# A change to a kernel

A Trainium2 kernel in raw Bass for eight cores. Each change is traced through the code before it is run; then its result is given, and at the end why.

## The inputs

From the reference program:

~~~python
D_MODEL = 1024
BATCH = 16
SEQ = 256
DEPTH = 1
DEC_BATCH = 8
DEC_SEQ = 1024
PAST_LEN = 512
GRID_W = 64
N_DIFF_HEADS = 6
DIFF_HEAD_DIM = 64
DIFF_V_DIM = 2 * DIFF_HEAD_DIM
N_FOURIER_HEADS = 4
FOURIER_HEAD_DIM = 64
D_FOURIER = N_FOURIER_HEADS * FOURIER_HEAD_DIM
D_ATTN = N_DIFF_HEADS * DIFF_V_DIM
D_MIX = D_FOURIER + D_ATTN
D_QK = N_DIFF_HEADS * 2 * DIFF_HEAD_DIM
D_IN = D_FOURIER + 2 * D_QK + D_ATTN
D_FF = 2816
CONV_W = 3
ROPE_THETA = 10000.0
EPS = 1e-6
Q_BLOCK = 128
def setup_inputs(seed: int = 0) -> dict:
    key = jax.random.key(seed)
    ks = jax.random.split(key, 26)
    f32 = jnp.float32
    def nrm(k, shape, s):
        return jax.random.normal(k, shape, f32) * s
    return {
        'x_prompt': nrm(ks[0], (BATCH, SEQ, D_MODEL), 1.0),
        'x_sample': nrm(ks[1], (DEC_BATCH, DEC_SEQ, D_MODEL), 1.0),
        'cache_k': nrm(ks[2], (DEC_BATCH, DEPTH, N_DIFF_HEADS, PAST_LEN, 2, DIFF_HEAD_DIM), 1.0),
        'cache_v': nrm(ks[3], (DEC_BATCH, DEPTH, N_DIFF_HEADS, PAST_LEN, DIFF_V_DIM), 1.0),
        'c': nrm(ks[4], (DEC_BATCH, D_MODEL), 1.0),
        'c_ctx': nrm(ks[5], (D_MODEL,), 1.0),
        'norm1_g': 1.0 + nrm(ks[6], (DEPTH, D_MODEL), 0.02),
        'norm2_g': 1.0 + nrm(ks[7], (DEPTH, D_MODEL), 0.02),
        'w_ada': nrm(ks[8], (DEPTH, D_MODEL, 6 * D_MODEL), 0.5 * D_MODEL ** -0.5),
        'b_ada': nrm(ks[9], (DEPTH, 6 * D_MODEL), 0.02),
        'w_in': nrm(ks[10], (DEPTH, D_MODEL, D_IN), D_MODEL ** -0.5),
        'q_norm_g': 1.0 + nrm(ks[11], (DEPTH, DIFF_HEAD_DIM), 0.02),
        'k_norm_g': 1.0 + nrm(ks[12], (DEPTH, DIFF_HEAD_DIM), 0.02),
        'lam_q1': nrm(ks[13], (DEPTH, DIFF_HEAD_DIM), 0.1),
        'lam_k1': nrm(ks[14], (DEPTH, DIFF_HEAD_DIM), 0.1),
        'lam_q2': nrm(ks[15], (DEPTH, DIFF_HEAD_DIM), 0.1),
        'lam_k2': nrm(ks[16], (DEPTH, DIFF_HEAD_DIM), 0.1),
        'subln_g': 1.0 + nrm(ks[17], (DEPTH, DIFF_V_DIM), 0.02),
        'w_out': nrm(ks[18], (DEPTH, D_MIX, D_MODEL), D_MIX ** -0.5),
        'w_gate': nrm(ks[19], (DEPTH, D_MODEL, D_FF), D_MODEL ** -0.5),
        'w_up': nrm(ks[20], (DEPTH, D_MODEL, D_FF), D_MODEL ** -0.5),
        'conv_w': nrm(ks[21], (DEPTH, CONV_W, D_FF), CONV_W ** -0.5),
        'conv_b': nrm(ks[22], (DEPTH, D_FF), 0.02),
        'w_down': nrm(ks[23], (DEPTH, D_FF, D_MODEL), D_FF ** -0.5),
    }
~~~

## The kernel

This version passes the check below. Parts that the changes do not touch are left out, as marked.

~~~python
import numpy as np
import ml_dtypes
import concourse.bass as bass
import concourse.mybir as mybir
from concourse.bass_utils import run_bass_kernel_spmd
from contextlib import ExitStack
F32 = mybir.dt.float32
BF16 = mybir.dt.bfloat16
AF = mybir.ActivationFunctionType
ALU = mybir.AluOpType
D = 1024
H = 6
DFF = 2816
NFC = DFF // 128
EPS = 1e-6
LAM_INIT = 0.8 - 0.6 * 1.0
NCORES = 8
NTOK = 1536
NV = 171
V_BADA, V_N1, V_N2, V_CS, V_CC, V_CW, V_CB, V_QG, V_KG, V_SG = 0, 48, 56, 64, 72, 80, 146, 168, 169, 170
def build_nc():
    nc = bass.Bass("TRN2", target_bir_lowering=False)
    def din(name, shape, dt=F32):
        return nc.dram_tensor(name, list(shape), dt, kind="ExternalInput").ap()
    def dout(name, shape, dt=F32):
        return nc.dram_tensor(name, list(shape), dt, kind="ExternalOutput").ap()
# ... lines 27 to 46 left out
    with es:
        def sb(name, shape, dt=F32):
            return es.enter_context(nc.sbuf_tensor(name, list(shape), dt))
        def sem(name):
            return es.enter_context(nc.semaphore(name))
        ps_all = es.enter_context(nc.psum_tensor("ps_all", [128, 4096], F32))
        def bank(i, n=512, off=0):
            return ps_all[:, i * 512 + off: i * 512 + off + n]
# ... lines 55 to 61 left out
        lam_t = sb("lam_t", [128, 8])
        epsc = sb("epsc", [128, 1])
        tmp16 = sb("tmp16", [128, 3, 16])
        dftc = sb("dftc", [128, 1026], BF16)[:]
# ... lines 66 to 69 left out
        ARENA_BYTES = R0 + 131456
        arena = sb("arena", [128, ARENA_BYTES // 4])
        def carve(off, shape, dt=F32):
            n = 1
            for s_ in shape[1:]:
                n *= s_
            if dt == F32:
                assert off + 4 * n <= ARENA_BYTES
                ap = arena[:, off // 4: off // 4 + n]
            else:
                assert off + 2 * n <= ARENA_BYTES
                ap = arena[:, off // 4: off // 4 + n // 2].bitcast(BF16)
            if len(shape) == 3:
                ap = ap.rearrange("p (a b) -> p a b", a=shape[1])
            elif len(shape) == 4:
                ap = ap.rearrange("p (a b c) -> p a b c", a=shape[1], b=shape[2])
            return ap
# ... lines 87 to 105 left out
        bS = carve(R0 + 110880, [128, 512])
        win_slots = [carve(o_, [128, 8, 512], BF16) for o_ in (R0 + 61728, R0 + 69920, R0 + 78112, 0, 8192)]
        sq_r = [carve(R0 + 86304 + i * 1024, [128, 512], BF16) for i in range(2)]
        qnb_r = [carve(R0 + 88352 + i * 1024, [128, 512], BF16) for i in range(2)]
        ln_r = [carve(R0 + 90400 + i * 2048, [128, 512]) for i in range(2)]
        qn_r = [carve(R0 + 94496 + i * 2048, [128, 512]) for i in range(2)]
        t1_r = [carve(R0 + 98592 + i * 2048, [128, 512]) for i in range(2)]
        t2_b = carve(R0 + 129408, [128, 512])
        ropeT = carve(R0 + 102688, [128, 2, 1024])
        cosT, sinT = ropeT[:, 0, :], ropeT[:, 1, :]
        vst_r = [carve(R0 + 113024 + i * 3072, [128, 768]) for i in range(2)]
        kst_r = [carve(R0 + 119168 + i * 2048, [128, 512]) for i in range(2)]
        kT_cache = carve(R0 + 123264, [128, 6, 512], BF16)
        V_cache = carve(R0 + 61728, [128, 4, 6, 130], BF16)
        NE = 8
        E_r = [carve(R0 + 67968 + i * 2048, [128, 2, 512], BF16) for i in range(NE)]
        oS = R0 + 67968 + NE * 2048
        OS = [carve(oS + i * 4128, [128, 8, 129]) for i in range(2)]
        wsq = [carve(oS + i * 4128, [128, 4, 128]) for i in range(2)]
        oS += 2 * 4128
        w_r = [carve(oS + i * 2048, [128, 4, 128]) for i in range(2)]
        oS += 2 * 2048
        on_r = [carve(oS + i * 1024, [128, 4, 128], BF16) for i in range(2)]
        oS += 2 * 1024
        rz = [carve(oS + i * 128, [128, 8]) for i in range(2)]
        rho = [carve(oS + i * 128 + 32, [128, 4]) for i in range(2)]
        rsq = [carve(oS + i * 128 + 48, [128, 4]) for i in range(2)]
        ssq = [carve(oS + i * 128 + 64, [128, 4]) for i in range(2)]
        vv = [carve(oS + i * 128 + 80, [128, 4]) for i in range(2)]
        rs = [carve(oS + i * 128 + 96, [128, 4]) for i in range(2)]
        tsc = [carve(oS + i * 128 + 112, [128, 4]) for i in range(2)]
        oS += 256
        xn2e = carve(oS, [128, 512])
        oS += 2048
        rstd2 = [carve(oS, [128, 512]), carve(R0 + 129408, [128, 512]), carve(R0 + 34080, [128, 512])]
        oS += 2048
        assert oS <= R0 + 104736
        wout = carve(R0 + 104736, [128, 8, D], BF16)
        wa1 = [carve(R0 + o_, [128, 8, 256], BF16) for o_ in (104736, 108832, 113024, 117120)]
        NX = 3
        wgx = [carve(R0 + 12480 + f * 4096, [128, 8, 128], BF16) for f in range(NX)]
        wux = [carve(R0 + 12480 + f * 4096 + 2048, [128, 8, 128], BF16) for f in range(NX)]
        sq2e = [carve(R0 + o_, [128, 512], BF16) for o_ in [24768 + k * 1024 for k in range(6)] + [121120, 122144]]
        sq2 = [carve(R0 + 31008 + i * 1024, [128, 512], BF16) for i in range(3)]
        xn2 = [carve(R0 + 36128 + i * 2048, [128, 512]) for i in range(3)]
        uT = carve(R0, [128, NFC, NTOK], BF16)
        NGU = 6
        t1x_r = [carve(R0 + 42272 + i * 2048, [128, 512]) for i in range(3)]
        t1f = [carve(R0 + 67584 + i * 6144, [128, NTOK]) for i in range(2)]
        wg_r = [carve(R0 + 79872 + i * 4096, [128, 8, 128], BF16) for i in range(NGU)]
        wu_r = [carve(R0 + 79872 + i * 4096 + 2048, [128, 8, 128], BF16) for i in range(NGU)]
        wd_off = [104448, 110080, 115712, 121344, 79872 + 4096, 79872 + 9728, 79872 + 15360, 104448]
        wd = [carve(R0 + o_, [128, NFC, 128], BF16) for o_ in wd_off]
        neglam = lam_t[:, 5:6]
        sgs = lam_t[:, 6:7]
        d_vec, d_cbf, d_lamb = [sem("d_" + n) for n in ("vec", "cbf", "lamb")]
        d_x = [[sem("d_x%d_%d" % (i, q)) for q in range(4)] for i in range(3)]
        d_wa0 = [sem("d_wa0_%d" % i) for i in range(8)]
        d_wa1 = [sem("d_wa1_%d" % i) for i in range(4)]
        d_win = [sem("d_win%d" % i) for i in range(5)]
        d_win0b, d_win1b = sem("d_win0b"), sem("d_win1b")
# ... lines 167 to 189 left out
        f_rz, f_rho, f_rsq, f_w, f_sq = sem("f_rz"), sem("f_rho"), sem("f_rsq"), sem("f_w"), sem("f_sq")
        f_ss, f_vv, f_ln, f_rs, f_t = sem("f_ss"), sem("f_vv"), sem("f_ln"), sem("f_rs"), sem("f_t")
        f_on, f_tr, f_ok = sem("f_on"), sem("f_tr"), sem("f_ok")
        op_mm, x1_ok, sq2_ok, ss2_mm = sem("op_mm"), sem("x1_ok"), sem("sq2_ok"), sem("ss2_mm")
# ... lines 194 to 203 left out
        NU = len(order)
        xf_no = [sum(1 for m, b in order[:u] if m < 2) for u in range(NU)]
        qk_no = [sum(1 for m, b in order[:u] if m >= 2) for u in range(NU)]
        rope_no = [sum(1 for m, b in order[:u] if m >= 2 and b < 2) for u in range(NU)]
        def unit(t):
            return order[t] + (t,) if 0 <= t < NU else (0, 0, -1)
        def is_qk(t):
            return 0 <= t < NU and order[t][0] >= 2
        def is_rope(t):
            return is_qk(t) and order[t][1] < 2
        def last_unit(g):
            return max(u for u in range(NU) if order[u][0] // 4 == g)
        def kst_unit(hh):
            return order.index((8 + hh, 2))
        pj_banks = (2, 4, 0, 1)
        first_unit = [min(u for u in range(NU) if order[u][1] == b) for b in n1_blocks]
        h_dve = [(0, 2, 3, 5, 6), (0, 2, 3, 5, 6), tuple(range(8))]
        h_act = [(1, 4, 7), (1, 4, 7), ()]
        def h_count(parts, i, k):
            return sum(len(p) for p in parts[:i]) + sum(1 for c_ in parts[i] if c_ <= k)
        def ss1_bank(i):
            return (0, 1, 6)[i]
        sq1_at = [(2, 0, 5), (2, 1, 6), (2, 2, 7), (2, 3, 7)]
        rstd1_at = {8: 2}
        xn1_at = {8: (2, 0, 1), 9: (2, 1, 2), 10: (2, 2, 3), 11: (2, 3, 4)}
        T_UH, T_U, T_POS, T_PR = 18, 19, (24, 26), 28
        T_V = (16, 17, 18, 23, 25, 27, 30, 32, 34, 36, 39, 42)
        T_END = NU + 2
        v_order = (8, 9, 0, 1, 10, 11) + tuple(range(2, 8))
        v_no = [v_order.index(i) for i in range(12)]
        f2 = [(fc, p_) for p_ in range(2) for fc in range(2)]
        groups = []
        for hh in range(H):
            groups.append(("p", hh, 1024))
            groups.append(("s", hh, 0))
        for hh in range(H):
            groups.append(("s", hh, 512))
        NG = len(groups)
        aun = []
        for gi, (kind, hh, q0) in enumerate(groups):
            nt = 12 if kind == "s" else 2
            for ti in range(nt):
                aun.append((gi, ti, ti == 0, ti == nt - 1))
        NA = len(aun)
        NP = NA // 2
        pairs = [(0, 1), (2, 3)]
        p_end = [max(u for u in range(NA) if aun[u][0] == g) // 2 + 1 for g in range(NG)]
        p_last = max(g for g in range(NG) if groups[g][0] == "p")
        q0_last = max(g for g in range(NG) if groups[g][2] == 0)
        handover = set(p + 1 for p in p_end)
        ln_at = [min(2 * p_end[g] + 8, NA - 1) for g in range(NG)]
        def slot(p):
            return (p, 0 if p in handover else 1)
        ada_at = [slot(p) for p in (5, 8, 9, 10, 14, 15, 16, 18, 21, 22, 23, 25, 28, 29, 30, 32)]
        tr_at = [slot(p_end[g] + 5) for g in range(q0_last)] + [(49, 0), (55, 0), (61, 0), (67, 0), (73, 0), (78, 1)]
        op_at = [[(p, 1 if p == first and first != 43 else slot(p)[1]) for p in (first, first + 1, first + 2)]
                 for first in (43, 46, 49, 52, 55, 58, 61, 64)]
        ss_at = [(69, 1), (70, 1), (71, 1)]
        b7_users = [u for t_, u in sorted(
            [(ada_at[n], ("ada", n)) for n in range(16)] + [(tr_at[g], ("tr", g)) for g in range(NG - 1)]
            + [(op_at[j][0], ("op", j)) for j in range(8)] + [(ss_at[0], ("ss", 0))])]
        b7_users.append(("tr", NG - 1))
        b7_before = {b7_users[i]: b7_users[i - 1] for i in range(1, len(b7_users))}
        def done(at):
            return at[0] + (0.9 if at[1] else 0.4)
        blocks = (2, 0, 1)
        u_p = max(u for u in range(NA) if groups[aun[u][0]][0] == "p")
        def combine_key(g):
            return p_end[g] + (1.57 if p_end[g] + 1 in p_end else 0.6)
        fin_order = sorted([(p_end[g] + 0.55, "ev", g) for g in range(NG)]
                           + [(combine_key(g), "w", g) for g in range(NG)]
                           + [(p_end[g] + 3.3, "ss", g) for g in range(NG - 1)]
                           + [(p_end[g] + 4.75, "on", g) for g in range(NG - 1)]
                           + [(done(tr_at[g]), "mix", g) for g in range(NG - 1)]
                           + [(done(ada_at[n]), "ada", n) for n in range(16)]
                           + [(done(ada_at[15]) + 0.05, "g2", 0)]
                           + [(done(op_at[j][2]), "x1", j) for j in range(8)]
                           + [(ss_at[2][0] + 1.7 + 0.8 * k, "h2", k) for k in range(8)])
        pool_order = sorted([(combine_key(g) + 0.9, "sq", g) for g in range(NG)]
                            + [(done(ada_at[n - 4]) + 0.02, "wa", n) for n in range(4, 16)]
                            + [(done(ada_at[15]) + 0.02, "wout", 0)]
                            + [(p_end[p_last] + 1 + f, "gux", f) for f in range(NX)])
        def k_tile(g, ti, p_):
            kind, hh, q0 = groups[g]
            if kind == "p":
                return kT_p[:, hh, 256 * p_ + ti * 128: 256 * p_ + (ti + 1) * 128]
            if ti >= 8:
                return kT_cache[:, hh, (ti - 8) * 128:(ti - 7) * 128]
            return kT_s[:, hh, ti * 128:(ti + 1) * 128]
        def q_cols(g, c0, n):
            kind, hh, q0 = groups[g]
            if kind == "p":
                return qT_p[:, hh, c0:c0 + n]
            return qT_s[:, hh, q0 + c0:q0 + c0 + n]
        def v_tile(g, ti, qb):
            kind, hh, q0 = groups[g]
            if kind == "p":
                return V_own[:, 8 + 2 * (qb // 2) + ti, hh, 0:129]
            if ti >= 8:
                return V_cache[:, ti - 8, hh, 0:129]
            return V_own[:, ti, hh, 0:129]
        def o_region(r):
            o0 = (4 + r // 3) * 512 + (r % 3) * 129
            return ps_all[:, o0:o0 + 129]
        def mixed(k, b):
            return (foT[:, k] if k < 2 else mixT[:, k])[:, b * 512:(b + 1) * 512]
        def ffn_bank(f, i):
            return (6 * f + i) % 8
        def tail_bank(i, m):
            return (0, 1, 2)[m % 3] if i == 1 else (4, 5, 6)[m % 3]
        def early_bank(f, i):
            return ((2, 5), (0, 3), (1, 4))[f][i]
        def done_g(f):
            return 3 * f - min(f, NX)
        def done_cv(f):
            return 4 * f - 2 * min(f, NX)
        def nblk(f):
            return 2 if f < NX else 3
        def wg(f):
            return wgx[f] if f < NX else wg_r[(f - NX) % NGU]
        def wu(f):
            return wux[f] if f < NX else wu_r[(f - NX) % NGU]
        def down_bank(j):
            return (6 * NFC + j) % 8
        def t1x(f):
            return t1x_r[f]
        def halves(ap, a, e):
            return ap.rearrange("p (s t) -> p s t", s=2)[:, :, a:e]
        def taps(ap, a, e):
            return ap[:, 1024:1536].rearrange("p (s t) -> p s t", s=2)[:, :, a:e]
        def pe_program(h):
            def ada_part(j, slots, landed, bk):
                for qq in range(4):
                    h.wait_ge(landed[qq], 16)
                    for c2 in range(2):
                        c = 2 * qq + c2
                        for k in range(8):
                            ins = h.matmul(bank(bk, 2, 2 * c), slots[qq][:, k, c2 * 128:(c2 + 1) * 128], sT[:, k, :], start=(k == 0), stop=(k == 7))
                    ins.then_inc(ada_mm, 1)
            def sumsq1(i, q):
                if i == 2:
                    h.wait_ge(ada_ev, 2)
                h.wait_ge(sq1_ok, 4 * i + q + 1)
                for k in (2 * q, 2 * q + 1):
                    ins = h.matmul(bank(ss1_bank(i)), ones_bf, sq1[:, k, :], start=(k == 0), stop=(k == 7))
                ins.then_inc(ss1_mm, 1)
# ... lines 350 to 356 left out
            def project(u):
                m, b = order[u]
                g, mc = m // 4, m % 4
                h.wait_ge(d_win[g], 16)
                if g == 0 and mc < 2:
                    h.wait_ge(d_win0b, 16)
                if g == 1 and mc >= 2:
                    h.wait_ge(d_win1b, 16)
                if u == 0:
                    h.wait_ge(ln1_ok, 2)
                if u >= 4 and order[u - 4][0] < 2:
                    h.wait_ge(xf_cp, xf_no[u - 4] + 1)
                if u >= 4 and order[u - 4][0] >= 2:
                    h.wait_ge(qn_ok, qk_no[u - 4] + 1)
                for k in range(8):
# ... lines 372 to 380 left out
            def mean_square(u):
                v = qk_no[u]
                h.wait_ge(sq_ok, v + 1)
                if v > 0:
                    h.wait_ge(ln_ok, v)
                h.matmul(bank(3), blk64, sq_r[v % 2], start=True, stop=True).then_inc(ms_mm, 1)
            def rotate(u):
                w = rope_no[u]
                h.wait_ge(cast_ok, w + 1)
                if w > 0:
                    h.wait_ge(t2_ok, w)
                h.matmul(bank(5), perm, qnb_r[w % 2], start=True, stop=True).then_inc(rot_mm, 1)
            def fourier_halves():
                h.wait_ge(d_dftc, 16)
                h.wait_ge(xf_cp, 6)
                h.wait_ge(xh_ok, 2)
                h.wait_ge(xr_ok, 1)
                h.wait_ge(v_eva, 2)
                for fc in range(2):
                    ins = h.matmul(ps_all[0:1, 6 * 512 + fc * 128:6 * 512 + fc * 128 + 128], xh[:, fc:fc + 1], dftc[:, 0:128], start=True, stop=True)
                ins.then_inc(uh_mm, 1)
            def fourier_channels(i):
# ... lines 403 to 405 left out
                if i == 1:
                    h.wait_ge(v_evd, 3)
                if i >= 2 and i % 2 == 0:
                    h.wait_ge(fu_eva, i // 2)
                if i >= 2 and i % 2 == 1:
                    h.wait_ge(fu_evd, i // 2)
                for fc in range(2):
# ... lines 413 to 433 left out
            def fourier_prompt(n):
# ... lines 435 to 444 left out
                for jl in range(2):
                    for cs in range(2):
                        ins = h.matmul(bank(6 + n % 2, 256), u_tok[:, 4 + 2 * p_ + jl, fc * 256 + cs * 128: fc * 256 + cs * 128 + 128],
                                       dftp[:, jl, cs * 256: cs * 256 + 256], start=(jl == 0 and cs == 0), stop=(jl == 1 and cs == 1))
                ins.then_inc(f2_mm, 1)
            def values(n):
# ... lines 451 to 474 left out
            for t in range(T_END):
                if t < NU:
                    project(t)
                if t >= NU and t in T_V:
                    values(T_V.index(t))
                for i, q, t_ in sq1_at:
# ... lines 481 to 493 left out
                if T_PR <= t < T_PR + 2:
                    fourier_prompt(2 * (t - T_PR))
                    fourier_prompt(2 * (t - T_PR) + 1)
                if t < NU and t in T_V:
                    values(T_V.index(t))
            def bank7_free(user):
                kind, n = b7_before.get(user, ("none", 0))
                if kind == "tr":
                    h.wait_ge(f_ok, n + 1)
                if kind == "ada":
                    h.wait_ge(ada_ev, 2 + n + 1)
                if kind == "op":
                    h.wait_ge(x1_ok, n + 1)
                if kind == "ss":
                    h.wait_ge(ln2_ok, n + 1)
            def ada_quarter(n):
                bank7_free(("ada", n))
                h.wait_ge(d_wa1[n % 4], 16 * (n // 4 + 1))
                for c2 in range(2):
                    for k in range(8):
                        ins = h.matmul(bank(7, 2, 2 * c2), wa1[n % 4][:, k, c2 * 128:(c2 + 1) * 128], sT[:, k, :], start=(k == 0), stop=(k == 7))
                ins.then_inc(ada_mm, 1)
            def out_proj(j, part):
                b, m = 2, j
                if part == 0:
                    bank7_free(("op", j))
                    h.wait_ge(f_ok, p_last + 1)
                    h.wait_ge(d_wout, 16)
                for k in ((0, 1, 2), (3, 4, 5), (6, 7))[part]:
                    ins = h.matmul(bank(7), wout[:, k, m * 128:(m + 1) * 128], mixed(k, b), start=(k == 0), stop=(k == 7))
                if part == 2:
                    ins.then_inc(op_mm, 1)
            def sumsq2_all(part):
                if part == 0:
                    bank7_free(("ss", 0))
                    h.wait_ge(sq2_ok, 8)
                for k in ((0, 1, 2), (3, 4, 5), (6, 7))[part]:
                    ins = h.matmul(bank(7), ones_bf, sq2e[k], start=(k == 0), stop=(k == 7))
                if part == 2:
                    ins.then_inc(ss2_mm, 1)
            def transposes(g):
                h.wait_ge(f_on, g + 1)
                bank7_free(("tr", g))
                for qb in range(4):
                    ins = h.matmul(bank(7, 128, qb * 128), on_r[g % 2][:, qb, :], ident, start=True, stop=True)
                ins.then_inc(f_tr, 1)
# ... lines 540 to 561 left out
            def weighted_values(u):
                g, ti, first, last = aun[u]
                E = E_r[u % NE]
# ... lines 565 to 574 left out
                for r in range(8):
# ... lines 576 to 578 left out
                    ins = h.matmul(o_region(r), E[:, r // 4, qb * 128:(qb + 1) * 128], v_tile(g, ti, qb),
                                   start=first and r % 3 == 0, stop=last, skip_group_check=True)
                    if last and r in (2, 5):
                        ins.then_inc(o_mm, 1)
                ins.then_inc(av_mm, 1)
            def early_gate(f):
                if f == 0:
                    h.wait_ge(h2_d, 8)
                h.wait_ge(d_gux[f], 32)
                for k in range(8):
                    ins = h.matmul(bank(early_bank(f, 0)), wgx[f][:, k, :], hT[:, k, 1024:1536], start=(k == 0), stop=(k == 7))
                ins.then_inc(gx_mm, 1)
            def early_up(f):
                if f == 0:
                    h.wait_ge(x1_ok, 24)
                for k in range(8):
                    ins = h.matmul(bank(early_bank(f, 1)), wux[f][:, k, :], hT[:, k, 1024:1536], start=(k == 0), stop=(k == 7))
                ins.then_inc(ux_mm, 1)
            def visitors(at):
                if at in tr_at:
                    transposes(tr_at.index(at))
                if at in ada_at:
                    ada_quarter(ada_at.index(at))
                for j in range(8):
                    if at in op_at[j]:
                        out_proj(j, op_at[j].index(at))
                if at in ss_at:
                    sumsq2_all(ss_at.index(at))
# ... lines 607 to 615 left out
            def sumsq2(i, m):
                h.wait_ge(sq2_ok, 8 * i + m + 1)
                h.matmul(bank((7, 3, 7)[i]), ones_bf, sq2[(8 * (i - 1) + m) % 3], start=(m == 0), stop=(m == 7)).then_inc(ss2_mm, 1)
            def out_proj_unit(i, m):
                b = blocks[i]
                if m >= 3:
                    h.wait_ge(x1_ok, 8 * i + m - 2)
                for k in range(8):
                    ins = h.matmul(bank(tail_bank(i, m)), wout[:, k, m * 128:(m + 1) * 128], mixed(k, b),
                                   start=(k == 0), stop=(k == 7))
                ins.then_inc(op_mm, 1)
                if m >= 2:
                    sumsq2(i, m - 2)
            h.wait_ge(f_ok, q0_last + 1)
            h.wait_ge(e_ok, NA)
            for m in range(8):
                out_proj_unit(1, m)
                if m == 5:
                    transposes(NG - 1)
            h.wait_ge(o_ev, 3 * NG)
            h.wait_ge(f_ok, NG)
            for m in range(8):
                out_proj_unit(2, m)
                if m < 2:
                    sumsq2(1, 6 + m)
            def gate_block(f, b):
                if f >= NX:
                    h.wait_ge(d_gu[(f - NX) % NGU], 32 * ((f - NX) // NGU + 1))
                if f == 1 and b == 0:
                    h.wait_ge(h2_d, 12)
                    h.wait_ge(h2_a, 4)
                if f == 1 and b == 1:
                    h.wait_ge(ln2_ok, 3)
                if f == 0:
                    h.wait_ge(cvx_ok, (4, 6)[b])
                if b == 2:
                    h.wait_ge(cv_ok, done_cv(f))
                elif f >= 2:
                    h.wait_ge(uT_ok, done_g(f - 2) + (b + 2 if f - 2 >= NX else 2))
                for k in range(8):
                    if f == 1 and b == 1:
                        if k % 2 == 0:
                            h.wait_ge(h2_d, 12 + k // 2 + 1)
# ... lines 659 to 662 left out
            def up_block(f, b):
                if f == 0:
                    h.wait_ge(uTx_ok, (2, 3)[b])
                if b < 2 and f >= 1:
                    h.wait_ge(cv_ok, done_cv(f))
                if b == 2:
                    h.wait_ge(uT_ok, done_g(f - 1) + 1)
                for k in range(8):
                    ins = h.matmul(bank(ffn_bank(f, 3 + b)), wu(f)[:, k, :], hT[:, k, b * 512:(b + 1) * 512], start=(k == 0), stop=(k == 7))
                ins.then_inc(u_mm, 1)
# ... lines 673 to 692 left out
            for j in range(24):
# ... lines 694 to 700 left out
                for f in range(NFC):
                    if j < 3 and f == NFC - 2:
                        h.wait_ge(uT_ok, done_g(NFC - 2) + b + 1)
                    if j < 3 and f == NFC - 1:
                        h.wait_ge(uT_ok, done_g(NFC - 1) + b + 1)
                    ins = h.matmul(bank(down_bank(j)), wd[d_][:, f, :], uT[:, f, b * 512:(b + 1) * 512], start=(f == 0), stop=(f == NFC - 1))
                ins.then_inc(dn_mm, 1)
        def act_program(h):
            cond = vec[:, V_CS:V_CS + 16]
            h.wait_ge(d_vec, 16)
            h.activation(out=tmp16[:, 0, :], in_=cond, func=AF.Exp, scale=-1.0).then_inc(s_cexp, 1)
            h.wait_ge(s_eps, 1)
            def square_x(i, q):
                b = n1_blocks[i]
                h.wait_ge(d_x[b][q], 16)
                if i > 0:
                    h.wait_ge(ss1_mm, 4 * (i - 1) + q + 1)
                h.activation(out=sq1[:, 2 * q:2 * q + 2, :], in_=x[b][:, 2 * q:2 * q + 2, :], func=AF.Square).then_inc(sq1_ok, 1)
            def rstd_of(i):
                h.wait_ge(ss1_mm, 4 * i + 4)
                h.activation(out=rstd1[i], in_=bank(ss1_bank(i)), func=AF.Ln, bias=epsc[:]).then_inc(ln1_ok, 1)
                h.wait_ge(ln1_ok, i + 1)
                h.activation(out=rstd1[i], in_=rstd1[i], func=AF.Exp, scale=-0.5).then_inc(rs1_ok, 1)
            def h_on_act(i, q0, q1):
                b = n1_blocks[i]
                cnd = 0 if b < 2 else 1
                if i == 0:
                    h.wait_ge(s_G, 1)
                    h.wait_ge(ada_ev, 2)
                for k in h_act[i]:
                    if q0 <= k // 2 < q1:
                        h.wait_ge(xn_ok, 4 * i + k // 2 + 1)
                        h.activation(out=hT[:, k, b * 512:(b + 1) * 512], in_=x[b][:, k, :], func=AF.Identity,
                                     scale=G1[:, k, cnd:cnd + 1], bias=mods[:, 0, k, cnd:cnd + 1]).then_inc(h_a, 1)
            for i in range(2):
                for q in range(4):
                    square_x(i, q)
                rstd_of(i)
            h.wait_ge(s_pre, 5)
            h.activation(out=lam_t[:, 2:4], in_=lam_t[:, 0:2], func=AF.Exp).then_inc(s_cexp, 1)
            h_on_act(0, 0, 4)
            h_on_act(1, 0, 4)
            def squared(u):
                m, b = order[u]
                h.wait_ge(pj_mm, u + 1)
                src_ = bank(pj_banks[u % 4])
                if m < 2 and b == 1:
                    h.wait_ge(xr_ok, 1)
                    h.activation(out=xh[:, m:m + 1], in_=bank(pj_banks[u % 4], 1), func=AF.Copy).then_inc(xh_ok, 1)
                    h.activation(out=xr[:, m, 511:0:-1], in_=bank(pj_banks[u % 4], 511, 1), func=AF.Copy).then_inc(xf_cp, 1)
                elif m < 2:
                    dst = xp[:, m, :] if b == 2 else xe[:, m, :]
                    h.activation(out=dst, in_=src_, func=AF.Copy).then_inc(xf_cp, 1)
# ... lines 754 to 758 left out
            def rstd_of_unit(u):
                v = qk_no[u]
                h.wait_ge(ms_mm, v + 1)
                if v >= 2:
                    h.wait_ge(qn_ok, v - 1)
                h.activation(out=ln_r[v % 2], in_=bank(3), func=AF.Ln, bias=epsc[:]).then_inc(ln_ok, 1)
                h.wait_ge(ln_ok, v + 1)
                h.activation(out=ln_r[v % 2], in_=ln_r[v % 2], func=AF.Exp, scale=-0.5).then_inc(rs_ok, 1)
            def values(n):
                i = v_order[n]
                h.wait_ge(v_mm, n + 1)
                if i < 8:
                    h.activation(out=V_own[:, i, 0:2, 0:128], in_=bank(6, 256).rearrange("p (h d) -> p h d", d=128), func=AF.Copy).then_inc(v_eva, 1)
                else:
                    if i >= 10:
                        h.wait_ge(v_cast, i - 9)
                        h.wait_ge(d_nv[i % 2], 16)
                    h.activation(out=vst_r[i % 2][:, 0:256], in_=bank(6, 256), func=AF.Copy).then_inc(v_eva, 1)
# ... lines 777 to 781 left out
                for i, q, t_ in sq1_at:
                    if t == t_:
                        square_x(i, q)
                if t in rstd1_at:
                    rstd_of(rstd1_at[t])
                if t == T_UH:
                    h.wait_ge(uh_mm, 1)
                    h.activation(out=uh, in_=ps_all[0:1, 6 * 512:6 * 512 + 256], func=AF.Copy).then_inc(uh_ok, 1)
                if T_U <= t < T_U + 4:
                    h.wait_ge(fu_mm, 2 * (t - T_U) + 1)
                    h.activation(out=u_tok[:, 2 * (t - T_U), :], in_=bank(6), func=AF.Copy).then_inc(fu_eva, 1)
                if t in T_POS:
                    fc = T_POS.index(t)
                    h.wait_ge(fs_mm, fc + 1)
                    if fc == 1:
                        h.wait_ge(fs_ok, 3)
                    h.activation(out=bS, in_=bank(7), func=AF.Copy).then_inc(fs_b, 1)
                    h.activation(out=foT[:, fc, 512:513], in_=bank(7, 1), func=AF.Copy).then_inc(fs_t, 1)
                if T_PR <= t < T_PR + 2:
                    n = 2 * (t - T_PR) + 1
                    fc, p_ = f2[n]
                    h.wait_ge(f2_mm, n + 1)
                    h.activation(out=foT[:, fc, 1024 + 256 * p_:1280 + 256 * p_], in_=bank(7, 256), func=AF.Copy).then_inc(f2_eva, 1)
                if t in T_V:
                    values(T_V.index(t))
            def rstd_of_block(i):
                h.wait_ge(ss2_mm, (1, 9, 17)[i])
                h.activation(out=rstd2[i], in_=bank((7, 3, 7)[i]), func=AF.Ln, bias=epsc[:]).then_inc(ln2_ok, 1)
                h.wait_ge(ln2_ok, i + 1)
                h.activation(out=rstd2[i], in_=rstd2[i], func=AF.Exp, scale=-0.5).then_inc(rs2_ok, 1)
            def rstd_of_group(g):
                h.wait_ge(f_vv, g + 1)
                h.activation(out=rs[g % 2], in_=vv[g % 2], func=AF.Ln, scale=1.0 / 128, bias=epsc[:]).then_inc(f_ln, 1)
                h.wait_ge(f_ln, g + 1)
                h.activation(out=rs[g % 2], in_=rs[g % 2], func=AF.Exp, scale=-0.5).then_inc(f_rs, 1)
            def early_linear(f):
                h.wait_ge(gx_mm, f + 1)
                h.activation(out=t1x(f), in_=bank(early_bank(f, 0)), func=AF.Identity,
                             scale=vec[:, V_CW + 22 + f:V_CW + 22 + f + 1], bias=vec[:, V_CB + f:V_CB + f + 1]).then_inc(t1x_a, 1)
            def early_silu(f):
                h.wait_ge(cvx_ok, 2 * f + 2)
                h.activation(out=t1x(f), in_=t1x(f), func=AF.Silu).then_inc(six_ok, 1)
            def square_x1(i, m):
                h.wait_ge(x1_ok, 8 * i + m + 1)
                if i == 0:
                    h.wait_ge(av_mm, u_p + 1)
                    dst = sq2e[m]
                else:
                    n = 8 * (i - 1) + m
                    if n >= 3:
                        h.wait_ge(ss2_mm, 1 + n - 2)
                    dst = sq2[n % 3]
                h.activation(out=dst, in_=x[blocks[i]][:, m, :], func=AF.Square).then_inc(sq2_ok, 1)
            for t in range(NA):
                E = E_r[t % NE]
                pr = pairs[t % 2]
                h.wait_ge(qk_mm, t + 1)
                if t >= NE:
                    h.wait_ge(av_mm, t - NE + 1)
                h.activation(out=E.rearrange("p c n -> p (c n)"), in_=ps_all[:, pr[0] * 512: pr[0] * 512 + 1024],
                             func=AF.Exp, scale=0.125).then_inc(e_ok, 1)
                for g in range(NG - 1):
                    if ln_at[g] == t:
                        rstd_of_group(g)
                for j in range(8):
                    if t == 2 * op_at[j][2][0] + 4:
                        square_x1(0, j)
                if t == 2 * ss_at[2][0] + 2:
                    rstd_of_block(0)
            def h2_odd(i, k):
                b = blocks[i]
                h.wait_ge(xn2_ok, 8 * i + k + 1)
                h.activation(out=hT[:, k, b * 512:(b + 1) * 512], in_=xn2[1 + (k // 2) % 2], func=AF.Identity,
                             scale=G2[:, k, 0:1], bias=mods[:, 3, k, 0:1]).then_inc(h2_a, 1)
            for m in range(8):
                square_x1(1, m)
                if m == 2:
                    rstd_of_group(NG - 1)
            rstd_of_block(1)
            for m in range(8):
                square_x1(2, m)
                if m % 2 == 1:
                    h2_odd(1, m)
            early_linear(0)
            rstd_of_block(2)
            for k in range(1, 8, 2):
                h2_odd(2, k)
                if k in (3, 7):
                    early_linear(1 + k // 7)
            for f in range(NX):
                early_silu(f)
            for f in range(NFC):
                w1 = vec[:, V_CW + 22 + f:V_CW + 22 + f + 1]
# ... lines 875 to 878 left out
                if f >= 2:
                    h.wait_ge(uT_ok, done_g(f - 1))
                h.activation(out=t1[:, 0:1024], in_=ps_all[:, g0 * 512:g0 * 512 + 1024], func=AF.Identity, scale=w1, bias=cb).then_inc(t1_a, 1)
                if f == NX:
                    h.wait_ge(uTx_ok, NX)
                if f >= NX:
                    h.wait_ge(g_mm, done_g(f) + 3)
                    h.activation(out=t1[:, 1024:1536], in_=bank(ffn_bank(f, 2)), func=AF.Identity, scale=w1, bias=cb).then_inc(t1_a, 1)
                h.wait_ge(cv_ok, done_cv(f + 1))
                cols = 1536 if f >= NX else 1024
                h.activation(out=t1[:, 0:cols], in_=t1[:, 0:cols], func=AF.Silu).then_inc(si_ok, 1)
        def dve_program(h):
            cond = vec[:, V_CS:V_CS + 16]
            h.memset(epsc[:], EPS).then_inc(s_eps, 1)
            h.wait_ge(s_cexp, 1)
            h.tensor_scalar(out=tmp16[:, 1, :], in0=tmp16[:, 0, :], scalar1=1.0, scalar2=None, op0=ALU.add).then_inc(s_pre, 1)
# ... lines 895 to 910 left out
            def ada_mods(g, j):
                h.wait_ge(ada_mm, 4 * g + 4)
                h.tensor_tensor(out=mods[:, j, :, :], in0=bank(6 + g, 16).rearrange("p (c t) -> p c t", t=2),
                                in1=vec[:, V_BADA + j * 8:V_BADA + j * 8 + 8].unsqueeze(2).to_broadcast([128, 8, 2]), op=ALU.add).then_inc(ada_ev, 1)
            def scale_of(Gm, j, vcol, evicted):
                h.wait_ge(ada_ev, evicted)
                h.scalar_tensor_tensor(out=Gm[:], in0=mods[:, j, :, :], scalar=1.0, in1=vec[:, vcol:vcol + 8].unsqueeze(2).to_broadcast([128, 8, 2]),
                                       op0=ALU.add, op1=ALU.mult).then_inc(s_G, 1)
            def norm1(i, q0, q1):
                b = n1_blocks[i]
                if q0 == 0:
                    h.wait_ge(rs1_ok, i + 1)
                for q in range(q0, q1):
                    xq = x[b][:, 2 * q:2 * q + 2, :]
                    h.tensor_tensor(out=xq, in0=xq, in1=rstd1[i].unsqueeze(1).to_broadcast([128, 2, 512]), op=ALU.mult).then_inc(xn_ok, 1)
                    if i == 2:
                        h_on_dve(i, q)
            def h_on_dve(i, q):
                b = n1_blocks[i]
                cnd = 0 if b < 2 else 1
                for k in h_dve[i]:
                    if k // 2 == q:
                        h.wait_ge(xn_ok, 4 * i + q + 1)
                        h.tensor_scalar(out=hT[:, k, b * 512:(b + 1) * 512], in0=x[b][:, k, :], scalar1=G1[:, k, cnd:cnd + 1],
                                        scalar2=mods[:, 0, k, cnd:cnd + 1], op0=ALU.mult, op1=ALU.add).then_inc(h_d, 1)
# ... lines 936 to 948 left out
            def normalised(u):
# ... lines 950 to 953 left out
                h.wait_ge(rs_ok, v + 1)
                if b == 2 and m < 8:
                    dst = qT_p[:, m - 2, :]
                elif b == 2:
                    dst = kst_r[m % 2]
                    if m >= 10:
# ... lines 960 to 980 left out
            def values(n):
                i = v_order[n]
                h.wait_ge(v_mm, n + 1)
                if i < 8:
                    h.tensor_copy(out=V_own[:, i, 2:6, 0:128], in_=bank(7).rearrange("p (h d) -> p h d", d=128)).then_inc(v_evd, 1)
                else:
                    if i >= 10:
                        h.wait_ge(v_cast, i - 9)
                        h.wait_ge(d_nv[i % 2], 16)
                    h.tensor_copy(out=vst_r[i % 2][:, 256:768], in_=bank(7)).then_inc(v_evd, 1)
# ... lines 991 to 1016 left out
            def evict(g):
                s_ = g % 2
                u_last = max(u for u in range(NA) if aun[u][0] == g)
                o = OS[s_]
                of = o.rearrange("p r d -> p (r d)")
# ... lines 1022 to 1029 left out
            def combine(g):
                s_ = g % 2
                o = OS[s_]
                h.wait_ge(f_rz, g + 1)
                h.scalar_tensor_tensor(out=rho[s_].unsqueeze(2), in0=o[:, 0:4, 128:129], scalar=neglam, in1=rz[s_][:, 4:8].unsqueeze(2),
                                       op0=ALU.mult, op1=ALU.mult).then_inc(f_rho, 1)
                h.tensor_tensor(out=rsq[s_], in0=rz[s_][:, 0:4], in1=rz[s_][:, 0:4], op=ALU.mult).then_inc(f_rsq, 1)
                h.wait_ge(f_rho, g + 1)
                for qb in range(4):
                    h.scalar_tensor_tensor(out=w_r[s_][:, qb, :], in0=o[:, 4 + qb, 0:128], scalar=rho[s_][:, qb:qb + 1], in1=o[:, qb, 0:128],
                                           op0=ALU.mult, op1=ALU.add).then_inc(f_w, 1)
            def sum_of_squares(g):
                s_ = g % 2
                h.wait_ge(f_sq, g + 1)
                h.tensor_reduce(out=ssq[s_], in_=wsq[s_], axis=mybir.AxisListType.X, op=ALU.add).then_inc(f_ss, 1)
                h.wait_ge(f_ss, g + 1)
                h.wait_ge(f_rsq, g + 1)
                h.tensor_tensor(out=vv[s_], in0=ssq[s_], in1=rsq[s_], op=ALU.mult).then_inc(f_vv, 1)
            def scaled(g):
                s_ = g % 2
                h.wait_ge(f_rs, g + 1)
                h.tensor_tensor(out=tsc[s_], in0=rs[s_], in1=rz[s_][:, 0:4], op=ALU.mult).then_inc(f_t, 1)
                h.wait_ge(f_t, g + 1)
                h.tensor_tensor(out=on_r[s_], in0=w_r[s_], in1=tsc[s_].unsqueeze(2).to_broadcast([128, 4, 128]), op=ALU.mult).then_inc(f_on, 1)
            def to_mix(g):
                kind, hh, q0 = groups[g]
                h.wait_ge(f_tr, g + 1)
                h.tensor_scalar(out=mixT[:, 2 + hh, q0:q0 + 512], in0=bank(7), scalar1=sgs, scalar2=None, op0=ALU.mult).then_inc(f_ok, 1)
            def ada_quarter_mods(n):
                j, c0 = 2 + n // 4, 2 * (n % 4)
                h.wait_ge(ada_mm, 8 + n + 1)
                h.tensor_tensor(out=mods[:, j, c0:c0 + 2, :], in0=bank(7, 4).rearrange("p (c t) -> p c t", t=2),
                                in1=vec[:, V_BADA + j * 8 + c0:V_BADA + j * 8 + c0 + 2].unsqueeze(2).to_broadcast([128, 2, 2]), op=ALU.add).then_inc(ada_ev, 1)
            def residual(j, src_):
                b, m = blocks[j // 8], j % 8
                cnd = 0 if b < 2 else 1
                h.wait_ge(op_mm, j + 1)
                if j == 0:
                    h.wait_ge(s_G, 2)
                if m == 0:
                    h.wait_ge(d_xr[b], 16)
                h.scalar_tensor_tensor(out=x[b][:, m, :], in0=src_, scalar=mods[:, 2, m, cnd:cnd + 1], in1=x[b][:, m, :],
                                       op0=ALU.mult, op1=ALU.add).then_inc(x1_ok, 1)
# ... lines 1073 to 1089 left out
            def early_conv(f):
                gp = bank(early_bank(f, 0))
                w0 = vec[:, V_CW + f:V_CW + f + 1]
                w2 = vec[:, V_CW + 44 + f:V_CW + 44 + f + 1]
                h.wait_ge(t1x_a, f + 1)
                h.scalar_tensor_tensor(out=halves(t1x(f), 1, 256), in0=halves(gp, 0, 255), scalar=w0, in1=halves(t1x(f), 1, 256), op0=ALU.mult, op1=ALU.add).then_inc(cvx_ok, 1)
                h.wait_ge(cvx_ok, 2 * f + 1)
                h.scalar_tensor_tensor(out=halves(t1x(f), 0, 255), in0=halves(gp, 1, 256), scalar=w2, in1=halves(t1x(f), 0, 255), op0=ALU.mult, op1=ALU.add).then_inc(cvx_ok, 1)
            def early_product(f):
                h.wait_ge(six_ok, f + 1)
                h.wait_ge(ux_mm, f + 1)
                h.tensor_tensor(out=uT[:, f, 1024:1536], in0=t1x(f), in1=bank(early_bank(f, 1)), op=ALU.mult).then_inc(uTx_ok, 1)
# ... lines 1102 to 1137 left out
            for f in range(NFC):
# ... lines 1139 to 1143 left out
                gp = bank(ffn_bank(f, 2)).rearrange("p (s t) -> p s t", s=2)
                h.wait_ge(t1_a, 2 * f + 2 - min(f + 1, NX))
                h.scalar_tensor_tensor(out=t1[:, 1:1024], in0=gs[:, 0:1023], scalar=w0, in1=t1[:, 1:1024], op0=ALU.mult, op1=ALU.add).then_inc(cv_ok, 1)
                if f >= NX:
# ... lines 1148 to 1163 left out
        def pool_program(h):
            def load_win(g):
                h.dma_start(out=win_slots[g], in_=w_in[g]).then_inc(d_win[g], 16)
# ... lines 1167 to 1184 left out
            def reload_x(b):
                h.dma_start(out=x[b], in_=xT[:, b, :, :]).then_inc(d_xr[b], 16)
# ... lines 1187 to 1201 left out
            def cast_values(n):
                i = v_order[n]
                h.wait_ge(v_evd, n + 1)
                h.wait_ge(v_eva, n + 1)
                h.tensor_copy(out=V_own[:, i, :, 0:128], in_=vst_r[i % 2].rearrange("p (h d) -> p h d", d=128)).then_inc(v_cast, 1)
# ... lines 1207 to 1223 left out
            def load_wa1(n):
                if n >= 4:
                    h.wait_ge(ada_mm, 8 + n - 3)
                h.dma_start(out=wa1[n % 4], in_=w_ada[8 + n]).then_inc(d_wa1[n % 4], 16)
# ... lines 1228 to 1254 left out
            def load_gu(f):
                s_ = (f - NX) % NGU
                if f >= NX + NGU:
                    h.wait_ge(u_mm, done_g(f - NGU) + 3)
                h.dma_start(out=wg_r[s_], in_=w_gate[f]).then_inc(d_gu[s_], 16)
                h.dma_start(out=wu_r[s_], in_=w_up[f]).then_inc(d_gu[s_], 16)
            h.wait_ge(f_ok, NG)
            h.wait_ge(h2_d, 8)
            for f in range(NX, NX + NGU):
# ... lines 1264 to 1287 left out
            def store_keys(hh):
                h.wait_ge(qn_ok, qk_no[kst_unit(hh)] + 1)
                h.dma_start(out=nkT[:, hh, :], in_=kst_r[hh % 2]).then_inc(d_nk[hh % 2], 16)
            def store_values(ti):
                pi, tt = ti // 2, ti % 2
                h.wait_ge(v_eva, v_no[8 + ti] + 1)
                h.wait_ge(v_evd, v_no[8 + ti] + 1)
                h.dma_start(out=nv[pi, :, tt * 128:(tt + 1) * 128, :].rearrange("h s d -> s h d"),
                            in_=vst_r[ti % 2].rearrange("p (h d) -> p h d", d=128)).then_inc(d_nv[ti % 2], 16)
# ... lines 1297 to 1319 left out
def _consts():
# ... lines 1321 to 1347 left out
    C = np.zeros((128, 128)); Sn = np.zeros((128, 128))
# ... lines 1349 to 1352 left out
    rows = np.concatenate([np.tile(alt, (128, 1)), alt[:128, None], np.zeros((128, 1))], 1)
# ... lines 1354 to 1358 left out
    def posdft(n):
        tt = np.arange(n)
        aa = 2 * np.pi * ((np.outer(tt, tt)) % n) / n
        sc = 1.0 / np.sqrt(n * 64.0)
        m = np.concatenate([np.cos(aa) * sc, -np.sin(aa) * sc], 1)
        return m.reshape(n // 128, 128, 2 * n).transpose(1, 0, 2).astype(bf)
    return dict(c_bf=cbf, c_rope=rope, c_dftc=dftc, c_dfts=dfts, c_dftp=posdft(256))
_CACHE = {}
def _in_maps(inp):
# ... lines 1368 to 1370 left out
    def chunks(w, cols):
        w = np.asarray(w, np.float32)
        return np.ascontiguousarray(w.reshape(w.shape[0] // 128, 128, w.shape[1] // cols, cols).transpose(2, 1, 0, 3))
# ... lines 1374 to 1380 left out
    def col(v, n):
        return np.asarray(v, np.float32).reshape(n, 128).T
    maps = []
    for i in range(NCORES):
# ... lines 1385 to 1392 left out
        vt[:, V_QG] = np.tile(np.asarray(inp["q_norm_g"][0], np.float32), 2)
        vt[:, V_KG] = np.tile(np.asarray(inp["k_norm_g"][0], np.float32), 2)
# ... lines 1395 to 1417 left out
~~~

## The check

Each version is built for the chip and then run in the instruction-level simulator with its race detector on. The run must end, and the outputs must be finite and agree with the reference within bounds. A version can fail by a data race, a semaphore race, a deadlock, NaN or inf, wrong values, a read of memory that it has not written, or a refusal by the build. The simulator fills memory that was never written with NaN and refuses most reads of bytes that still belong to an earlier tile.

## Change 1, to the kernel above

~~~diff
--- before.py
+++ after.py
@@ -133,6 +133,8 @@
         ssq = [carve(oS + i * 128 + 64, [128, 4]) for i in range(2)]
         vv = [carve(oS + i * 128 + 80, [128, 4]) for i in range(2)]
         rs = [carve(oS + i * 128 + 96, [128, 4]) for i in range(2)]
+        vv2 = carve(oS, [128, 2, 32])[:, :, 20:24]
+        rs2 = carve(oS, [128, 2, 32])[:, :, 24:28]
         tsc = [carve(oS + i * 128 + 112, [128, 4]) for i in range(2)]
         oS += 256
         xn2e = carve(oS, [128, 512])
@@ -251,12 +253,13 @@
         p_last = max(g for g in range(NG) if groups[g][0] == "p")
         q0_last = max(g for g in range(NG) if groups[g][2] == 0)
         handover = set(p + 1 for p in p_end)
-        ln_at = [min(2 * p_end[g] + 8, NA - 1) for g in range(NG)]
+        with_next = [g % 2 == 1 and g < p_last for g in range(NG)]
+        ln_at = [-1 if with_next[g] else min(2 * p_end[g] + 8, NA - 1) for g in range(NG)]
         def slot(p):
             return (p, 0 if p in handover else 1)
-        ada_at = [slot(p) for p in (5, 8, 9, 10, 14, 15, 16, 18, 21, 22, 23, 25, 28, 29, 30, 32)]
-        tr_at = [slot(p_end[g] + 5) for g in range(q0_last)] + [(49, 0), (55, 0), (61, 0), (67, 0), (73, 0), (78, 1)]
-        op_at = [[(p, 1 if p == first and first != 43 else slot(p)[1]) for p in (first, first + 1, first + 2)]
+        ada_at = [slot(p) for p in (5, 8, 9, 10, 15, 16, 17, 18, 22, 23, 24, 25, 29, 30, 31, 32)]
+        tr_at = [slot(p_end[g] + 6) for g in range(q0_last)] + [(49, 0), (55, 0), (61, 0), (67, 0), (73, 0), (78, 1)]
+        op_at = [[(p, 1 if p == first else slot(p)[1]) for p in (first, first + 1, first + 2)]
                  for first in (43, 46, 49, 52, 55, 58, 61, 64)]
         ss_at = [(69, 1), (70, 1), (71, 1)]
         b7_users = [u for t_, u in sorted(
@@ -273,7 +276,7 @@
         fin_order = sorted([(p_end[g] + 0.55, "ev", g) for g in range(NG)]
                            + [(combine_key(g), "w", g) for g in range(NG)]
                            + [(p_end[g] + 3.3, "ss", g) for g in range(NG - 1)]
-                           + [(p_end[g] + 4.75, "on", g) for g in range(NG - 1)]
+                           + [(p_end[g + with_next[g]] + 4.75, "on", g) for g in range(NG - 1)]
                            + [(done(tr_at[g]), "mix", g) for g in range(NG - 1)]
                            + [(done(ada_at[n]), "ada", n) for n in range(16)]
                            + [(done(ada_at[15]) + 0.05, "g2", 0)]
@@ -809,6 +812,11 @@
                 h.activation(out=rstd2[i], in_=bank((7, 3, 7)[i]), func=AF.Ln, bias=epsc[:]).then_inc(ln2_ok, 1)
                 h.wait_ge(ln2_ok, i + 1)
                 h.activation(out=rstd2[i], in_=rstd2[i], func=AF.Exp, scale=-0.5).then_inc(rs2_ok, 1)
+            def rstd_of_two_groups(g):
+                h.wait_ge(f_vv, g + 1)
+                h.activation(out=rs2, in_=vv2, func=AF.Ln, scale=1.0 / 128, bias=epsc[:]).then_inc(f_ln, 2)
+                h.wait_ge(f_ln, g + 1)
+                h.activation(out=rs2, in_=rs2, func=AF.Exp, scale=-0.5).then_inc(f_rs, 2)
             def rstd_of_group(g):
                 h.wait_ge(f_vv, g + 1)
                 h.activation(out=rs[g % 2], in_=vv[g % 2], func=AF.Ln, scale=1.0 / 128, bias=epsc[:]).then_inc(f_ln, 1)
@@ -841,7 +849,9 @@
                 h.activation(out=E.rearrange("p c n -> p (c n)"), in_=ps_all[:, pr[0] * 512: pr[0] * 512 + 1024],
                              func=AF.Exp, scale=0.125).then_inc(e_ok, 1)
                 for g in range(NG - 1):
-                    if ln_at[g] == t:
+                    if ln_at[g] == t and g > 0 and with_next[g - 1]:
+                        rstd_of_two_groups(g)
+                    elif ln_at[g] == t:
                         rstd_of_group(g)
                 for j in range(8):
                     if t == 2 * op_at[j][2][0] + 4:
~~~

### Trace

1. The diff, in order.
   - Views `vv2`, `rs2`: columns 20:24 and 24:28 of a `[128, 2, 32]` carve at `oS`.
   - `with_next` marks groups; `ln_at` is -1 for those.
   - `ada_at`, `tr_at`, `op_at`: PE positions of the bank 7 users.
   - `fin_order`: the "on" key of a marked group takes the next group's `p_end`.
   - `rstd_of_two_groups`: Ln and Exp over both slots; `f_ln` and `f_rs` each rise by 2.
   - The ACT loop chooses between the pair form and the single form.

2. Numbers. Group 2k has 2 units and 2k+1 has 12, up to g11; g12 to g17 have 12 each. So NG = 18, NA = 156, and `p_end` = 1, 7, 8, 14, 15, 21, 22, 28, 29, 35, 36, 42, 48, 54, 60, 66, 72, 78. `p_last` = 10 and `q0_last` = 11. `with_next` is true for 1, 3, 5, 7, 9, so the pairs are (1,2), (3,4), (5,6), (7,8), (9,10). `ln_at` is 10, -1, 24, -1, 38, -1, 52, -1, 66, -1, 80, 92, 104 and so on. No t equals -1, and `with_next[g - 1]` is true exactly for g = 2, 4, 6, 8, 10. Groups 0 and 11 upward stay single.

3. Do the views name the right bytes? `vv[i]` is at `oS + i * 128 + 80`, which is float 32i + 20; `rs[i]` is at +96, float 32i + 24. The carve precedes `oS += 256` and holds 64 floats. For g = 2, slot 0 is g2 and slot 1 is g1. Both views are `[128, 2, 4]` with element steps along the partition and dim 0 untouched, in fp32 SBUF; bias is the `[128,1]` `epsc`. The operands are legal for ScalarE.

4. Are both `vv` slots written before the Ln? `h.wait_ge(f_vv, g + 1)` at g = 2 needs 3. `sum_of_squares` runs on the DVE in "ss" key order, 4.3, 10.3, 11.3, 17.3, 18.3, so 3 means g0, g1, g2. At g = 10, 11 means all through g10. No NaN is read.

5. Semaphore counts. g0 leaves `f_ln` = `f_rs` = 1. The pair makes `f_ln` 3, and `h.wait_ge(f_ln, g + 1)` needs 3, so Exp follows the finished Ln. `f_rs` becomes 3; `scaled(1)` waits for 2 and `scaled(2)` for 3, both met by that one increment. After g10 both stand at 11, after g11 at 12, and `rstd_of_group(17)` reaches 18. Only ACT increments either, so no foreign increment can meet a wait. Is an increment of 2 legal? The Trainium skill's overview gives compute semaphores increments of 1, against 16 for DMA, as a key constraint. It states no refusal of 2 on an engine instruction, so some risk about the builder remains; the arithmetic itself is consistent.

6. Does `scaled(1)` sit before `sum_of_squares(2)` on the DVE, which would deadlock against the pair's `f_vv` wait? Its key is now p_end[2] + 4.75 = 12.75, equal to that of g2; the tie sorts by g. ss of g2 is 11.3, so it comes first. Middle pair (5,6): ss of g6 25.3, on 26.75. Last pair (9,10): ss of g10 39.3, on 40.75. All five have this shape. The ordering closes.

7. Transposes against ACT. `tr_at` becomes 7, 13, 14, 20, 21, 27, 28, 34, 35, 41, 42, all slot 1, then the six fixed positions: 17 entries. `transposes(1)` at (13,1) needs `f_on` 2, hence the ACT work after unit 24, a unit of pair 12. Exp 24 waits `av_mm` 17, that is units through 16, of pair 8. The former code already placed g2's transposes at (13,1) with `ln_at` 24, so the distance is unchanged for even groups and is the same for odd ones. The `scores` lines are partly left out; the position is one already used.

8. Bank 7. `ada_at` is now (5,1) (8,0) (9,0) (10,1) (15,0) (16,0) (17,1) (18,1) (22,0) (23,0) (24,1) (25,1) (29,0) (30,0) (31,1) (32,1). None equals a transpose position. First users: ada0 (5,1), tr0 (7,1), ada1 (8,0). Middle: tr1 (13,1), tr2 (14,1), ada4 (15,0). Later: tr10 (42,1), op0 (43,1), (44,1), (45,1). `b7_before` is rebuilt from the same lists, so ada4 waits `f_ok` 3 and op0 waits `f_ok` 11. Does any user fall between the three parts of an `out_proj`? (49,0), (55,0), (61,0) each lie just before the first part at (49,1), (55,1), (61,1); (67,0) follows (66,1). None splits an accumulation.

9. DVE order against PE order. mix1 is 13.9, ev3 14.55, mix2 14.9, ada4 15.4, ev4 15.55, w3 15.57, w4 15.6, ada5 16.4. Ada4 at (15,0) waits for mix2, which waits behind ev3. `evict` is partly left out, but its key lies after slot 0 and before slot 1's done time of step 14, and the PE has left step 14 by (15,0). ev7 28.55 and mix6 28.9 before ada12 repeat this, as do ev11 42.55 and mix10 42.9 before op0. Moving op0 from (43,0) to (43,1) only delays its wait. No cycle appears.

10. Pool order. wa8 is 15.42, wa9 16.42, sq of g3 16.47, sq of g4 16.5, wa10 17.92. wa9 waits `ada_mm` 14, from ada5 at (16,0), which needs mods4 at 15.4 and nothing from sq. ss of g3 at 17.3 comes afterwards. Around (1,2): wa6 9.42 precedes sq of g1 9.47 and needs ada2 at (9,0). Ada8 at (22,0) needs wa8, key 15.42. Wout still follows ada15 at 32.9, well before 43. The chain always moves forward.

11. Reuse of the slots. Does the pair overwrite `rs[0]` while `scaled(0)` reads it? `scaled(0)` (5.75) precedes ss of g2 on the DVE, a strict FIFO in the Trainium skill's PSUM page; FIFO alone is not completion, yet `h.wait_ge(f_t, g + 1)` proves the `rs` reader finished. For (3,4), `scaled(1)` and `scaled(2)` passed their `f_t` waits at 12.75, before ss of g4. Does ss of g3 (17.3) overwrite `vv[1]` before Ln has read it? The DVE passed `f_rs` at 12.75, after Exp, which waited on Ln.

12. Longer lives for an odd group. `scaled(1)` reads `rz[1]` and `w_r[1]` at 12.75; ev3 is 14.55 and w3 15.57. For (9,10): 40.75 against ev11 42.55 and w11 42.6. `on_r[1]` is rewritten by `scaled(3)` at 19.75, after mix1 (13.9) waited `f_tr` 2. `scaled(11)` at 46.75 follows mix9 at 41.9, and `scaled(12)` at 52.75 follows mix10 at 42.9. All stay ordered.

13. The strided views span `tsc[0]`, `rz[1]` and `ssq[1]` without naming them. Between ss and on of a pair the DVE runs at most an ada eviction (18.9 for g4, 25.9 for g6), which writes `mods`. Nothing touches the spanned bytes in that window.

14. Weighing. The riskiest new access is the joint read of `vv2` and write of `rs2`; `h.wait_ge(f_vv, g + 1)` and the later "on" key close it. The only unsettled point is whether the builder accepts an increment of 2, and no printed rule refuses it. The forecast is a pass.

Verdict before the run: it passes the check (chance of passing: 86 in 100).

### Result

The version passed the check. It also gave the right result on a Trainium2 chip.

## Why change 1 passed

A near version deadlocked:

~~~text
DeadlockException: Deadlock detected!
simulate(): machine quiescent with 5 timeline(s) still parked — deadlock:
  Core 0: PE waits for DVE, DVE waits for PE.
  Core 0: PE is stuck at I-2068 (EventSemaphore, just before kernel.py:517): f_ok (Sem228) is 2 and must be >= 3. DVE I-7703 (TensorScalarPtr, kernel.py:1067) would add 1, but comes 1 instruction after I-7702, where DVE is stuck; 15 more instructions would add to it.
  Core 0: DVE is stuck at I-7702 (EventSemaphore, just before kernel.py:1067): f_tr (Sem227) is 2 and must be >= 3. PE I-2289 (Matmult, kernel.py:541) would add 1, but comes 221 instructions after I-2068, where PE is stuck; 10 more instructions would add to it.
[cut]
~~~

From that version to this one:

~~~diff
--- before.py
+++ after.py
@@ -259,5 +259,5 @@
             return (p, 0 if p in handover else 1)
         ada_at = [slot(p) for p in (5, 8, 9, 10, 15, 16, 17, 18, 22, 23, 24, 25, 29, 30, 31, 32)]
-        tr_at = [slot(p_end[g + g % 2] + 5) for g in range(q0_last)] + [(49, 0), (55, 0), (61, 0), (67, 0), (73, 0), (78, 1)]
+        tr_at = [slot(p_end[g] + 6) for g in range(q0_last)] + [(49, 0), (55, 0), (61, 0), (67, 0), (73, 0), (78, 1)]
         op_at = [[(p, 1 if p == first else slot(p)[1]) for p in (first, first + 1, first + 2)]
                  for first in (43, 46, 49, 52, 55, 58, 61, 64)]
~~~

The easiest place to break was the position list, because `visitors` calls `transposes(tr_at.index(at))` and `index` returns only the first match: a position listed twice runs one group and drops the other. This rule is in the code. The near version's `p_end[g + g % 2] + 5` gives groups 1 and 2 both (13, 1), and likewise each later pair, so `transposes(2)` is never issued.

`b7_before` still makes ada quarter 4, at (15, 0), wait for `f_ok` 3. `to_mix(2)` would add it but waits for `f_tr` 3. The message shows both stuck at 2. Its counts agree. PE I-2289 plus 10 more make 11 transposes left: groups 3, 5, 7, 9, the six fixed positions and the last group. DVE I-7703 plus 15 more make 16 of 18 `to_mix` still to come. I-2289 is likely `transposes(3)`.

The version that passed has `slot(p_end[g] + 6)`: 7, 13, 14, 20, 21, 27, 28, 34, 35, 41, 42, all different, so every group is transposed. Group 2 comes at (14, 1), before ada quarter 4. The pair's `h.wait_ge(f_vv, g + 1)` and the later "on" key keep the joint reciprocal square root ordered.

The trace in hindsight. The forecast was right. Steps 7 and 8 came closest, listing positions and bank 7 order, but neither tested the single match of `tr_at.index(at)`.

Step 7, "the distance is unchanged for even groups", is false: group 2 moved from (13, 1) to (14, 1) with `ln_at` still 24, one pair more.

Step 13, "at most an ada eviction", is false: between ss of g8 (32.3) and its on (33.75) lie the ada eviction at 32.9 and "g2" at 32.95; the call behind "g2" is not printed, but `scale_of` writes only the G tensor that it is given, so the conclusion stands.

The result settles the doubt in steps 5 and 14 over an increment of 2. Steps 7 and 9 leaned partly on left-out lines of `scores` and `evict`.

To carry over. When a change recomputes schedule positions that are looked up with `list.index`, check that all entries differ; a duplicate silently drops one producer while the waits derived from the list still count it.
